# A change to a kernel

A Trainium2 kernel in Tile. Each change is traced through the code before it is run; then its result is given, and at the end why.

## The inputs

From the reference program:

~~~python
D_MODEL = 1024
BATCH = 1
SEQ = 128
DEPTH = 1
DEC_BATCH = 1
DEC_SEQ = 1024
PAST_LEN = 128
GRID_W = 64
N_ATT_HEADS = 8
DIFF_HEAD_DIM = 64
V_HEAD_DIM = 2 * DIFF_HEAD_DIM
QK_WIDTH = N_ATT_HEADS * 2 * DIFF_HEAD_DIM
D_ATT = N_ATT_HEADS * V_HEAD_DIM
D_LRU = 1024
N_LRU_BLOCKS = 8
LRU_BLOCK = D_LRU // N_LRU_BLOCKS
CONV_WIDTH = 4
LRU_C = 8.0
D_MIX = D_ATT + D_LRU
SPLITS = (QK_WIDTH, 2 * QK_WIDTH, 2 * QK_WIDTH + D_ATT, 2 * QK_WIDTH + 2 * D_ATT, 2 * QK_WIDTH + 2 * D_ATT + D_LRU)
D_IN_TOTAL = 2 * QK_WIDTH + 2 * D_ATT + 2 * D_LRU
ROPE_BASE = 10000.0
Q_BLOCK = 128
EPS = 1e-6
kernel_name = "hybrid_diffattn_rglru_prefix_step"
_drawn_inputs = setup_inputs
def setup_inputs(seed: int = 0) -> dict:
    key = jax.random.key(seed)
    ks = jax.random.split(key, 32)
    f32 = jnp.float32
    nrm = lambda k, s, sc: jax.random.normal(k, s, f32) * sc
    a0 = jax.random.uniform(ks[20], (DEPTH, 2, D_LRU), f32, 0.9, 0.999)
    s0 = a0 ** (1.0 / LRU_C)
    return {
        "x_prompt": nrm(ks[0], (BATCH, SEQ, D_MODEL), 1.0),
        "x_sample": nrm(ks[1], (DEC_BATCH, DEC_SEQ, D_MODEL), 1.0),
        "cache_k": nrm(ks[2], (DEC_BATCH, DEPTH, PAST_LEN, N_ATT_HEADS, 2 * DIFF_HEAD_DIM), 1.0),
        "cache_v": nrm(ks[3], (DEC_BATCH, DEPTH, PAST_LEN, N_ATT_HEADS, V_HEAD_DIM), 1.0),
        "state_lru": nrm(ks[4], (DEC_BATCH, DEPTH, 2, D_LRU), 0.5),
        "c": nrm(ks[5], (DEC_BATCH, D_MODEL), 1.0),
        "c_ctx": nrm(ks[6], (D_MODEL,), 1.0),
        "w_ada": nrm(ks[7], (DEPTH, D_MODEL, 3 * D_MODEL), 0.5 * D_MODEL ** -0.5),
        "b_ada": nrm(ks[8], (DEPTH, 3 * D_MODEL), 0.02),
        "g_pre": 1.0 + nrm(ks[9], (DEPTH, D_MODEL), 0.02),
        "w_in": nrm(ks[10], (DEPTH, D_MODEL, D_IN_TOTAL), D_MODEL ** -0.5),
        "lambda_q1": nrm(ks[11], (DEPTH, DIFF_HEAD_DIM), 0.1),
        "lambda_k1": nrm(ks[12], (DEPTH, DIFF_HEAD_DIM), 0.1),
        "lambda_q2": nrm(ks[13], (DEPTH, DIFF_HEAD_DIM), 0.1),
        "lambda_k2": nrm(ks[14], (DEPTH, DIFF_HEAD_DIM), 0.1),
        "g_subln": 1.0 + nrm(ks[15], (DEPTH, V_HEAD_DIM), 0.02),
        "conv_w": nrm(ks[16], (DEPTH, CONV_WIDTH, D_LRU), CONV_WIDTH ** -0.5),
        "conv_b": nrm(ks[17], (DEPTH, D_LRU), 0.02),
        "w_rgate": nrm(ks[18], (DEPTH, 2, N_LRU_BLOCKS, LRU_BLOCK, LRU_BLOCK), LRU_BLOCK ** -0.5),
        "b_rgate": nrm(ks[19], (DEPTH, 2, D_LRU), 0.02),
        "w_igate": nrm(ks[21], (DEPTH, 2, N_LRU_BLOCKS, LRU_BLOCK, LRU_BLOCK), LRU_BLOCK ** -0.5),
        "b_igate": nrm(ks[22], (DEPTH, 2, D_LRU), 0.02),
        "lru_lambda": jnp.log(s0) - jnp.log1p(-s0),
        "w_out": nrm(ks[23], (DEPTH, D_MIX, D_MODEL), D_MIX ** -0.5),
        "g_post": 1.0 + nrm(ks[24], (DEPTH, D_MODEL), 0.02),
    }
def setup_inputs(seed=0):
    import zlib
    import numpy as np
    out = dict(_drawn_inputs(seed))
    spreads = {}
    factors = {'cache_k': 8.0,
     'cache_v': 8.0,
     'state_lru': 3.653,
     'g_pre': 2.991,
     'lambda_q1': 3.533,
     'lambda_k1': 8.0,
     'lambda_q2': 8.0,
     'lambda_k2': 8.0,
     'g_subln': 26.343,
     'b_rgate': 8.0,
     'b_igate': 7.495,
     'g_post': 22.65}
    for name, (base, spread) in spreads.items():
        noise = np.random.default_rng([zlib.crc32(name.encode()), seed]).standard_normal(out[name].shape)
        drawn = base * np.exp(spread * noise) if base else spread * noise
        out[name] = __import__('jax').numpy.asarray(drawn.astype(out[name].dtype))
    for name, factor in factors.items():
        out[name] = (out[name] * factor).astype(out[name].dtype)
    return out
~~~

## The kernel

This version passes the check below. Parts that the changes do not touch are left out, as marked.

~~~python
from contextlib import ExitStack
import numpy as np
import concourse.bass as bass
import concourse.tile as tile
from concourse import mybir
from concourse._compat import with_exitstack
from concourse.masks import make_identity
F32 = mybir.dt.float32
F32R = mybir.dt.float32r
F16 = mybir.dt.float16
I32 = mybir.dt.int32
AF = mybir.ActivationFunctionType
ALU = mybir.AluOpType
AX = mybir.AxisListType
PSUM = bass.MemoryType.PSUM
DRAM = bass.MemoryType.DRAM
P = 128
D = 1024
KT = D // P
NH = 8
HD = 64
CTX = 128
LAT = 1024
T = CTX + LAT
CH = 384
NCH = T // CH
KEYS = CTX + LAT
NT = T // P
UW = 1158
# ... lines 30 to 32 left out
SC = 32.0
LAM_INIT = 0.2
GRID_W = 64
GROUPS = [(8, 9, 10, 11), (12, 13, 14, 15), (0, 1, 2, 3), (4, 5)]
AMONG = (1, 2, 3, 4, 5, 6)
# ... lines 38 to 44 stand in the diff
def wt(n):
    return {4: 1.3}.get(n % 9, 1.0)
def _granules():
    out = dict(BEGIN)
    for count, a, b in SPANS:
        done, phase = 0, 0
        for n in range(a, b + 1):
            left = count - done
            want = count * sum(wt(i) for i in range(a, n + 1)) / sum(wt(i) for i in range(a, b + 1)) - done
            first = 1 if phase == 3 else 0
            if n % 9 == 4 and n > 4:
                first = (4 - phase) % 4
                second = 3 if want > first + 1.5 else 0
            elif phase == 0:
                second = 3
            elif phase == 3:
# ... lines 61 to 64 left out
            if n == NTILES - 1:
                first, second = first + second, 0
# ... lines 67 to 77 left out
VEC_OFF = {}
# ... lines 79 to 84 left out
def hybrid_step_kernel(ctx: ExitStack, tc: tile.TileContext, io):
    nc = tc.nc
    V, S, G, PE = nc.vector, nc.scalar, nc.gpsimd, nc.tensor
    const = ctx.enter_context(tc.tile_pool(name="const", bufs=1))
    dr = ctx.enter_context(tc.tile_pool(name="dr", bufs=1, space=DRAM))
    def f(ap):
        return ap.bitcast(F32)
    def move(out, in_):
# ... lines 93 to 98 stand in the diff
        PE.matmul(out, lhsT=ll, rhs=rh, start=False, stop=stop)
    qs = [dr.tile([P, NT, 4, P], F16, name=f"qs{h}") for h in range(NH)]
    ks = dr.tile([P, NH, 2, T + CTX], F16, name="ks")
    vs = [dr.tile([P, 2, 2, 10, P], F16, name=f"vs{i}") for i in range(NH // 2)]
    sgs = [dr.tile([P, T], F32, name=f"sgs{h}") for h in range(NH)]
    mixg = [dr.tile([P, NT, len(g), 2, P] if i < 2 else [P, len(g), 2, T], F32R, name=f"mix{i}")
            for i, g in enumerate(GROUPS)]
    mix = {kt: mixg[i][:, :, j] if i < 2 else mixg[i][:, j] for i, g in enumerate(GROUPS) for j, kt in enumerate(g)}
    gate_d = dr.tile([2, D], F32, name="gate_d")
    ctx.enter_context(tc.manual_schedule())
    vec = const.tile([P, NVEC], F32, name="vec")
    nc.sync.dma_start(out=vec, in_=io["vecs"])
# ... lines 111 to 113 left out
    ident = const.tile([P, P], F32, name="ident")
    onesf = const.tile([P, P], F32, name="onesf")
    epsc = const.tile([P, 1], F32, name="epsc")
    G.memset(onesf, 1.0)
    G.memset(epsc, EPS)
    make_identity(nc, ident)
    epsh = const.tile([P, NH], F32, name="epsh")
    lam = const.tile([P, 1], F32, name="lam")
# ... lines 122 to 127 stand in the diff
    stout = const.tile([P, 16], F32, name="stout")
    sc1 = const.tile([P, 2, KT], F32, name="sc1")
    sh1 = const.tile([P, 2, KT], F32, name="sh1")
    cs = const.tile([P, KT, 2], F32, name="cs")
    picks = const.tile([P, 2, 2], F32, name="picks")
    pick = const.tile([P, 2, 2], F32R, name="pick")
    G.memset(picks, 0.0)
    for w in range(2):
        G.memset(picks[:, w, w:w + 1], 1.0)
    V.tensor_copy(out=pick, in_=picks)
    def newton(k, x, y, t):
        yi = y.bitcast(I32)
        if k == 1:
            V.tensor_scalar(out=yi, in0=x.bitcast(I32), scalar1=0x7FFFFFFF, scalar2=1, op0=ALU.bitwise_and,
                            op1=ALU.logical_shift_right)
        elif k == 2:
            V.tensor_scalar(out=yi, in0=yi, scalar1=-1, scalar2=0x5EF759DF, op0=ALU.mult, op1=ALU.add)
        elif k % 3 == 0:
            V.tensor_tensor(out=t, in0=y, in1=y, op=ALU.mult)
        elif k % 3 == 1:
            V.tensor_tensor(out=t, in0=t, in1=x, op=ALU.mult)
# ... lines 149 to 154 stand in the diff
    wo_raws = {}
    def load_wo(kt, half):
        if half and kt in (6, 7):
            if kt == 6:
                wo_raws["last"] = kp.tile([P, 2, 512], F32, tag="vt", name="wor67")
# ... lines 160 to 162 left out
        nc.sync.dma_start(out=wo_raws[kt, half], in_=io["w_out"][kt * P:(kt + 1) * P, half * 512:(half + 1) * 512])
    wos = {}
    def split_wo(kt, half, eng=G):
        wh = kp.tile([P, 512], F32R, tag="woh", name=f"woh{kt}_{half}", bufs=8)
        wl = kp.tile([P, 512], F32R, tag="wol", name=f"wol{kt}_{half}", bufs=8)
        S.copy(out=wh, in_=wo_raws[kt, half])
        split_lo(eng, wl, wo_raws[kt, half], wh)
# ... lines 170 to 174 left out
    def load_v(h):
        vts[h] = kp.tile([P, 2, 10, P], F16, tag="vt", name=f"vt{h}")
        nc.sync.dma_start(out=vts[h], in_=vs[h // 2][:, h % 2])
    def load_q(n):
        h, i = tiles[n]
        qts[h, i] = kp.tile([P, 4, P], F16, tag="qt", name=f"qt{h}_{i}", bufs=5)
# ... lines 181 to 185 left out
        move(out=lts[g, t].rearrange("p k s c -> p (k s) c"), in_=src.rearrange("p k s c -> p (k s) c"))
    with ExitStack() as pa:
        psa = pa.enter_context(tc.tile_pool(name="psa", bufs=1, space=PSUM))
        def big(name):
            return psa.tile([P, 3, 512], F32, tag="big", name=name)
# ... lines 191 to 198 stand in the diff
            order.append((20 + n // 2, n % 2))
            if n in AMONG:
                h = AMONG.index(n)
                order.append((12 + h // 2, h % 2))
            if n + 1 < NH:
                order.append((16 + (n + 1) // 2, (n + 1) % 2))
        for pr in range(4):
            order += [(b + pr, m) for b in ((0, 4, 8) if pr else (0, 8, 4)) for m in range(2)]
# ... lines 207 to 233 stand in the diff
        def tick():
# ... lines 235 to 267 stand in the diff
            V.tensor_tensor(out=cs, in0=cs, in1=cond, op=ALU.mult)
            V.tensor_scalar(out=gsub, in0=vcol("g_subln"), scalar1=LAM_INIT - 1.0, scalar2=None, op0=ALU.mult)
            def softplus():
                z, az, ez, s_, s2, pz = (sp.tile([P, 16], F32, name=f"sp{i}") for i in range(6))
                V.tensor_scalar(out=z, in0=vcol("lru_lambda"), scalar1=-1.0, scalar2=None, op0=ALU.mult)
                V.tensor_tensor(out=az, in0=z, in1=vcol("lru_lambda"), op=ALU.min)
                S.activation(out=ez, in_=az, func=AF.Exp)
                V.tensor_scalar(out=s_, in0=ez, scalar1=2.0, scalar2=None, op0=ALU.add)
                V.reciprocal(out=s_, in_=s_)
                V.tensor_tensor(out=s_, in0=s_, in1=ez, op=ALU.mult)
                V.tensor_tensor(out=s2, in0=s_, in1=s_, op=ALU.mult)
                V.memset(pz, 1.0 / 17.0)
                for n in range(15, 0, -2):
                    V.tensor_tensor(out=pz, in0=pz, in1=s2, op=ALU.mult)
                    V.tensor_scalar(out=pz, in0=pz, scalar1=1.0 / n, scalar2=None, op0=ALU.add)
                V.tensor_tensor(out=pz, in0=pz, in1=s_, op=ALU.mult)
                V.tensor_scalar(out=z, in0=z, scalar1=0.0, scalar2=None, op0=ALU.max)
                V.scalar_tensor_tensor(out=z, in0=pz, scalar=2.0, in1=z, op0=ALU.mult, op1=ALU.add)
                V.tensor_scalar(out=spn, in0=z, scalar1=-8.0, scalar2=None, op0=ALU.mult)
                V.tensor_scalar(out=spp, in0=z, scalar1=8.0, scalar2=None, op0=ALU.mult)
            softplus()
# ... lines 289 to 311 stand in the diff
                for i in range(4):
                    PE.transpose(t4[:, i], modr[half, part][:, i * P:(i + 1) * P], ident[0:2, 0:2])
                kk = part * 8 + half * 4
                V.tensor_tensor(out=modT[:, kk:kk + 4], in0=t4,
                                in1=vec[:, ba + kk:ba + kk + 4].unsqueeze(2).to_broadcast([P, 4, 2]), op=ALU.add)
            def scales(half):
                k0 = half * 4
                for w in range(2):
# ... lines 320 to 325 stand in the diff
            def modulate(k, eng=V, hi=S):
                for w, a, b in ((1, 0, CTX), (0, CTX, T)):
                    if eng is V:
                        V.tensor_scalar(out=xt[k][:, a:b], in0=xt[k][:, a:b], scalar1=sc1[:, w, k:k + 1],
                                        scalar2=sh1[:, w, k:k + 1], op0=ALU.mult, op1=ALU.add)
                    else:
                        S.activation(out=xt[k][:, a:b], in_=xt[k][:, a:b], func=AF.Identity, scale=sc1[:, w, k:k + 1],
                                     bias=sh1[:, w, k:k + 1])
                if hi is S:
                    S.copy(out=hTh[k], in_=xt[k])
# ... lines 336 to 410 stand in the diff
            lprod = lamv[:, 0::2, :]
            lsum = const.tile([P, 2], F32, name="lsum")
            nsc = const.tile([P, 1], F32, name="nsc")
            def use():
                V.tensor_tensor(out=lprod, in0=lamv[:, 0::2, :], in1=lamv[:, 1::2, :], op=ALU.mult)
                V.tensor_reduce(out=lsum, in_=lprod, axis=AX.X, op=ALU.add)
                S.activation(out=lsum, in_=lsum, func=AF.Exp)
                V.tensor_tensor(out=lam, in0=lsum[:, 0:1], in1=lsum[:, 1:2], op=ALU.subtract)
                V.tensor_scalar(out=lam, in0=lam, scalar1=LAM_INIT, scalar2=None, op0=ALU.add)
# ... lines 420 to 422 left out
                V.reciprocal(out=nsc, in_=nsc)
# ... lines 424 to 427 left out
        lp = lp_.enter_context(tc.tile_pool(name="lp", bufs=2, reuse_waits="tile"))
        cw0 = VEC_OFF["conv_w"][0]
        cb0 = VEC_OFF["conv_b"][0]
        xp = [lp.tile([P, UW + 3], F32, tag="xp", name=f"xp{i}") for i in range(2)]
        for t_ in xp:
            G.memset(t_[:, 0:1], 0.0)
            G.memset(t_[:, 129:131], 0.0)
# ... lines 435 to 445 stand in the diff
            u = lp.tile([P, UW], F32, tag="u", name=f"u{n}")
            V.tensor_scalar(out=u, in0=x_[:, 0:UW], scalar1=vec[:, cw0 + n:cw0 + n + 1],
                            scalar2=vec[:, cb0 + n:cb0 + n + 1], op0=ALU.mult, op1=ALU.add)
            for j in range(1, 4):
                V.scalar_tensor_tensor(out=u, in0=x_[:, j:j + UW], scalar=vec[:, cw0 + 8 * j + n:cw0 + 8 * j + n + 1],
                                       in1=u, op0=ALU.mult, op1=ALU.add)
            uh = lp.tile([P, UW], F32R, tag="uh", name=f"uh{n}", bufs=1)
            S.copy(out=uh, in_=u)
            blk[n] = {"u": u, "uh": uh}
        def load_gw(n):
            gw = lp.tile([P, 4, P], F32, tag="gw", name=f"gw{n}", bufs=1)
            nc.sync.dma_start(out=gw[:, 0:2], in_=io["w_rgate"][:, n].rearrange("d p c -> p d c"))
            nc.sync.dma_start(out=gw[:, 2:4], in_=io["w_igate"][:, n].rearrange("d p c -> p d c"))
            blk["gw", n] = gw
        def round_gw(n):
            gwh = lp.tile([P, 4, P], F32R, tag="gwh", name=f"gwh{n}", bufs=1)
# ... lines 462 to 471 left out
        def gate(n, d, kind):
# ... lines 473 to 478 left out
            b0 = VEC_OFF["b_igate" if kind else "b_rgate"][0] + 8 * d + n
# ... lines 480 to 504 left out
        def scan(n, d):
# ... lines 506 to 508 left out
            s0 = VEC_OFF["state_lru"][0] + sidx
            step = 1 if d == 0 else -1
            for b0, b1, init in ((0, CTX, 0.0), (ULAT, ULAT + LAT, vec[:, s0:s0 + 1])):
                V.tensor_tensor_scan(out=h_[:, b0:b1][:, ::step], data0=a_[:, b0:b1][:, ::step],
# ... lines 513 to 527 stand in the diff
        def mixed(n):
            sg, hf = blk[n]["sg"], blk[n]["w", 0]
            for a, b, o in ((0, CTX, 0), (CTX, T, ULAT - CTX)):
                V.tensor_tensor(out=sg[:, a:b], in0=sg[:, a:b], in1=hf[:, a + o:b + o], op=ALU.mult)
        def mix_split(n):
            sg = blk[n]["sg"]
            mh = lp.tile([P, T], F32R, tag="a", name=f"lmh{n}")
            ml = lp.tile([P, T], F32R, tag="a", name=f"lml{n}")
            V.tensor_copy(out=mh, in_=sg)
            split_lo(V, ml, sg, mh)
            blk[n]["mix"] = (mh, ml)
# ... lines 539 to 552 stand in the diff
                    blk["q0"] = lp.tile([P, T + CTX], F32, tag="u", name="qfq0")
                qk_chunk(0, 0, blk["q0"], j)
        def qk_chunk(which, h, t_, j):
# ... lines 556 to 563 stand in the diff
        for n in range(NH):
            p = n - 1
            round_gw(n)
            if p >= 0:
# ... lines 568 to 576 left out
                gated(p, 1)
            gaccs = []
            for j in range(NCH):
                acc = small(f"g{n}_{j}")
# ... lines 581 to 595 stand in the diff
            asg = None
            if n in AMONG:
                h = AMONG.index(n)
                haccs = []
                for j in range(NCH):
                    acc = small(f"ga{h}_{j}")
# ... lines 602 to 615 stand in the diff
            gate(n, 0, 0)
            next_chunk(n, 0)
            if p >= 0:
                mixed(p)
# ... lines 620 to 627 left out
        def finish_state():
            nc.sync.dma_start(out=io["o_state"], in_=stout)
# ... lines 630 to 639 left out
        cosT = lp.tile([P, LAT], F32, tag="uh", name="cosT", bufs=1)
# ... lines 641 to 652 left out
        def qk_block(which, h):
            name = f"{'qk'[which]}{h}"
            w_ = T + CTX if which else T
            first = (which, h) == (0, 0)
            t_ = blk["q0"] if first else lp.tile([P, T + CTX], F32, tag="u", name=f"qf{name}")
            unit = qksc[:, which, h:h + 1]
            d = {}
            def squares():
                d["sq"] = lp.tile([P, 1], F32, tag="qsq", name=f"sq{name}")
                junk = lp.tile([P, T + CTX], F32, tag="a", name=f"j{name}")
                S.activation(out=junk[:, :w_], in_=t_[:, :w_], func=AF.Square, accum_out=d["sq"])
            def context_keys():
                tp = small(f"ktp{h}")
                PE.transpose(tp[:, :P], t_[:, :CTX], ident)
                ko = lp.tile([P, P], F32, tag="ko", name=f"ko{h}")
                S.copy(out=ko, in_=tp[:, :P])
                nc.sync.dma_start(out=io["o_k"][:, h * P:(h + 1) * P], in_=ko)
# ... lines 670 to 683 stand in the diff
                rope(t_, name)
            def halves():
                d["hl"] = lp.tile([P, 2, T + CTX], F16, tag="w", name=f"hl{name}")
                hi, lo = (d["hl"][:, x, :w_] for x in range(2))
                S.activation(out=hi, in_=t_[:, :w_], func=AF.Copy, scale=unit)
                V.scalar_tensor_tensor(out=lo, in0=t_[:, :w_], scalar=unit, in1=hi, op0=ALU.mult, op1=ALU.subtract)
            def send():
                for part in range(2):
                    for mp in range(2):
                        half = d["hl"][64 * mp:64 * mp + 64, part]
                        if which:
                            r = 64 * (mp ^ part)
                            nc.sync.dma_start(out=ks[r:r + 64, h, mp], in_=half)
                        else:
                            for r in (slice(0, 64), slice(64, 128)):
                                nc.sync.dma_start(out=qs[h][r, :, 2 * part + mp],
# ... lines 700 to 716 left out
        def v_block(pr):
            vf = [lp.tile([P, 10, P], F32, tag="gs0", name=f"vf{pr}_{m}") for m in range(2)]
            vmx = lp.tile([P, 2, 10], F32, tag="vmx", name=f"vmx{pr}")
            for m in range(2):
                nc.sync.dma_start(out=vf[m][:, 9], in_=io["cache_v"][:, (2 * pr + m) * P:(2 * pr + m + 1) * P])
            def vmax(t):
                for m in range(2):
                    V.tensor_reduce(out=vmx[:, m, t:t + 1], in_=vf[m][:, t], axis=AX.X, op=ALU.max, apply_absolute_value=True)
            hi, lo = wts[place[8 + pr, 0] // 2]
            for t in range(NT):
                acc = small(f"v{pr}_{t}")
                a3 = acc[:, :2 * P].rearrange("p (m c) -> p m c", m=2)
                c = slice(t * P, (t + 1) * P)
# ... lines 730 to 742 stand in the diff
            V.tensor_reduce(out=vm, in_=vmx, axis=AX.X, op=ALU.max)
            vr = lp.tile([2, 1], F32, tag="vr", name=f"vr{pr}")
            vb = lp.tile([2, P], F32, tag="vb", name=f"vb{pr}")
            sgv = lp.tile([P, 2], F32, tag="sgv", name=f"sgv{pr}")
            def peak():
                tp = small(f"vmt{pr}")
                PE.transpose(tp[0:2, :P], vm, ident)
                V.tensor_reduce(out=vr, in_=tp[0:2, :P], axis=AX.X, op=ALU.max)
                V.tensor_scalar(out=vr, in0=vr, scalar1=2.0 ** -100, scalar2=None, op0=ALU.max)
                V.tensor_scalar(out=vr.bitcast(I32), in0=vr.bitcast(I32), scalar1=0x7F800000, scalar2=None,
                                op0=ALU.bitwise_and)
                V.reciprocal(out=vr, in_=vr)
                V.tensor_scalar(out=vb, in0=onesf[0:2], scalar1=vr, scalar2=VSC, op0=ALU.mult, op1=ALU.mult)
            def spread():
                tp = small(f"vmu{pr}")
                PE.transpose(tp[:, 0:2], vb, ident[0:2, 0:2])
# ... lines 759 to 778 left out
        def gate_step(i):
            half, k = divmod(i, KT)
            c = slice(half * 512, (half + 1) * 512)
            if k % 2 == 0:
                grow["raw"] = lp.tile([P, 2, 512], F32, tag="sg", name=f"gwa{i}")
                nc.sync.dma_start(out=grow["raw"], in_=io["w_ada"][k * P:(k + 2) * P, 2 * D + half * 512:2 * D + half * 512 + 512]
                                  .rearrange("(k p) c -> p k c", p=P))
            raw = grow["raw"][:, k % 2]
            def add():
# ... lines 788 to 794 left out
            def split(w):
                s_ = grow["sum"][w]
                both = grow["hl"] = lp.tile([P, 2, 512], F32R, tag="gw", name=f"ghl{half}{w}", bufs=1)
                S.copy(out=both[:, 0], in_=s_)
                split_lo(V, both[:, 1], s_, both[:, 0])
            def total(w):
                if w == 0:
                    grow["acc"] = small(f"gacc{half}")
                acc = grow["acc"]
# ... lines 804 to 806 left out
            def bias():
                acc = grow["acc"]
# ... lines 809 to 820 left out
        for i in range(2 * KT):
            after(20 + 3 * i, (lambda i=i: gate_step(i)))
        for pr in range(NH // 2):
            for m in range(2):
                qk_block(0, 2 * pr + m)
            if pr == 0:
                v_block(pr)
            for m in range(2):
                qk_block(1, 2 * pr + m)
            if pr:
                v_block(pr)
        def g_block(pool, h):
            gaccs = []
            for j in range(NCH):
                acc = small(f"ga{h}_{j}")
# ... lines 836 to 845 stand in the diff
            tick()
        lp_.close()
        kp = ctx.enter_context(tc.tile_pool(name="kp", bufs=2, side="right", reuse_waits="tile"))
        gp_ = pa.enter_context(tc.tile_pool(name="gp", bufs=1, reuse_waits="tile"))
# ... lines 850 to 856 left out
        after(2, lambda: [split_wo(kt, 0, V if kt % 2 else G) for kt in GROUPS[0][:2]])
        after(3, lambda: [split_wo(kt, 0, V if kt % 2 else G) for kt in GROUPS[0][2:]])
# ... lines 859 to 869 left out
    with ExitStack() as pb:
        psb = pb.enter_context(tc.tile_pool(name="psb", bufs=2, space=PSUM, reuse_waits="tile"))
        kb = pb.enter_context(tc.tile_pool(name="kb", bufs=1, reuse_waits="tile"))
# ... lines 873 to 876 left out
        def small(name, tag):
            return psb.tile([P, 512], F32, tag=tag, name=name, bufs=1)
# ... lines 879 to 897 left out
        def out_evac(po, first, t, half, shared=False):
# ... lines 899 to 918 left out
        def scores(n, mp, between=None):
# ... lines 920 to 927 left out
            total = d["sm"] if mp else kqs[h][:, i:i + 1]
# ... lines 929 to 931 left out
            unit = back[:, h:h + 1]
# ... lines 933 to 976 left out
        def pv(n):
# ... lines 978 to 983 left out
            acc = small(f"pv{n}", "pv")
# ... lines 985 to 996 left out
        def gates(h):
            heads[h]["sg"] = kb.tile([P, T], F32, tag="x2", name=f"sga{h}")
# ... lines 999 to 1010 left out
        def scale(h):
# ... lines 1012 to 1015 left out
        def turn_use(out, h, j):
            sg = heads[h]["sg"][:, j * CH:(j + 1) * CH].rearrange("p (i c) -> p i c", i=3)
            V.scalar_tensor_tensor(out=sg, in0=out, scalar=gsub, in1=sg, op0=ALU.mult, op1=ALU.mult)
        def store(h, eng, mo, c):
            sg = heads[h]["sg"][:, c]
# ... lines 1021 to 1171 left out
        def gate_rows():
# ... lines 1173 to 1175 left out
            gb["junk"] = kp.tile([P, D], F32, tag="vt", name="junk")
# ... lines 1177 to 1211 left out
        bank = {"i": 0}
        def whole_unit(t, half, ready=None):
# ... lines 1214 to 1220 left out
        def last_tile(t, before_):
# ... lines 1222 to 1227 left out
            for x, (half, a, b) in enumerate(pieces):
                po = small(f"last{x}", ("po", "pv")[x]) if x < 2 else big(f"last{x}")[:, 0]
                c = slice(half * 512 + a, half * 512 + b)
                acc = acc_o[t][:, c]
# ... lines 1232 to 1288 left out
def _rope_tables():
    half = HD // 2
    nf = half // 2
    inv = (np.float32(10000.0) ** (-np.arange(nf, dtype=np.float32) * np.float32(2.0) / np.float32(half))).astype(np.float32)
# ... lines 1293 to 1304 left out
def _layouts(inputs):
# ... lines 1306 to 1315 left out
    xT = np.concatenate([xp, xs], axis=0).T.reshape(KT, P, T).transpose(1, 0, 2)
# ... lines 1317 to 1334 left out
def kernel(**inputs):
# ... lines 1336 to 1340 left out
    arrays, io = {}, {}
    for name, arr in host.items():
        arrays[f"in_{name}_dram"] = arr
        io[name] = nc.dram_tensor(f"in_{name}_dram", arr.shape, mybir.dt.from_np(arr.dtype), kind="ExternalInput").ap()
    for name, shape in _OUTS:
        io[name] = nc.dram_tensor(f"out_{name}_dram", shape, F32, kind="ExternalOutput").ap()
# ... lines 1347 to 1353 left out
~~~

## The check

Each version is built for the chip and then run in the instruction-level simulator with its race detector on. The run must end, and the outputs must be finite and agree with the reference within bounds. A version can fail by a data race, a semaphore race, a deadlock, NaN or inf, wrong values, a read of memory that it has not written, or a refusal by the build. The simulator fills memory that was never written with NaN and refuses most reads of bytes that still belong to an earlier tile. Tile gives a tile its slot at its first write; tiles of one tag take their slots in the order in which the code first writes them, while other ready work may be reordered; a deadlock over slots is found when the kernel is built.

## Change 1, to the kernel above

~~~diff
--- before.py
+++ after.py
@@ -38,7 +38,6 @@
 LAG = 4
 EVERY = 1
 NTILES = NH * NT
-BYPOOL = (0, 1, 2, 5)
 SOLO = 5
 BEGIN = {0: (4, 0), 1: (0, 4), 2: (4, 0), 3: (4, 4)}
 SPANS = ((124, 4, 48), (72, 49, 71))
@@ -93,6 +92,8 @@
         nc.sync.dma_start(out=f(out), in_=f(in_))
     def split_lo(eng, lo, val, hi):
         eng.tensor_tensor(out=lo, in0=val, in1=f(hi), op=ALU.subtract)
+    def split_lo16(eng, lo, val, hi):
+        eng.tensor_tensor(out=lo, in0=val, in1=hi, op=ALU.subtract)
     def mm3(out, lh, ll, rh, rl, start, stop):
         PE.matmul(out, lhsT=lh, rhs=rh, start=start, stop=False)
         PE.matmul(out, lhsT=lh, rhs=rl, start=False, stop=False)
@@ -122,6 +123,10 @@
     lsig = const.tile([P, 1], F32, name="lsig")
     qksc = const.tile([P, 2, NH], F32, name="qksc")
     back = const.tile([P, NH], F32, name="back")
+    uh = const.tile([P, 2], F32, name="uh")
+    wsq = const.tile([P, 48], F32, name="wsq")
+    wunit = const.tile([P, 48], F32, name="wunit")
+    winv = const.tile([P, 48], F32, name="winv")
     gsub = const.tile([P, 1], F32, name="gsub")
     spn = const.tile([P, 16], F32, name="spn")
     spp = const.tile([P, 16], F32, name="spp")
@@ -149,6 +154,13 @@
         else:
             V.scalar_tensor_tensor(out=y, in0=t, scalar=1.5, in1=y, op0=ALU.add, op1=ALU.mult)
     NEWTON = range(1, 12)
+    def power_of_two(out, total):
+        V.tensor_scalar(out=out, in0=total, scalar1=2.0 ** -60, scalar2=None, op0=ALU.max)
+        bits = out.bitcast(I32)
+        V.tensor_scalar(out=bits, in0=bits, scalar1=0x7FFFFFFF, scalar2=1, op0=ALU.bitwise_and,
+                        op1=ALU.logical_shift_right)
+        V.tensor_scalar(out=bits, in0=bits, scalar1=-1, scalar2=0x663759DF, op0=ALU.mult, op1=ALU.add)
+        V.tensor_scalar(out=bits, in0=bits, scalar1=0x7F800000, scalar2=None, op0=ALU.bitwise_and)
     tiles = [(h, i) for h in range(NH - 1) for i in range(NT)] + [(NH - 1, i) for i in (3, 4, 5, 6, 7, 8, 1, 2, 0)]
     NTL = len(tiles)
     kts, vts, qts, ots, kqs, st = {}, {}, {}, {}, {}, {}
@@ -191,8 +203,8 @@
         def small(name):
             return psa.tile([P, 512], F32, tag="small", name=name, bufs=5)
         hp = pa.enter_context(tc.tile_pool(name="hp", bufs=1))
-        hTh = [hp.tile([P, T], F32R, name=f"hTh{k}") for k in range(KT)]
-        hTl = [hp.tile([P, T], F32R, name=f"hTl{k}") for k in range(KT)]
+        hTh = [hp.tile([P, T], F16, name=f"hTh{k}") for k in range(KT)]
+        hTl = [hp.tile([P, T], F16, name=f"hTl{k}") for k in range(KT)]
         wp = pa.enter_context(tc.tile_pool(name="wp", bufs=2))
         order = [(16, 0)]
         for n in range(NH):
@@ -207,27 +219,53 @@
         order += [(12 + h // 2, h % 2) for h in range(len(AMONG), NH)]
         place = {x: i for i, x in enumerate(order)}
         raws, wts = {}, {}
-        cnt = {"load": 0, "split": 0, "tick": 0}
+        cnt = {"load": 0, "square": 0, "unit": 0, "cast": 0, "tick": 0}
+        junk = wp.tile([P, KT, P], mybir.dt.bfloat16, name="wjunk", bufs=1)
         def w_load():
             i = cnt["load"]
             if i < len(order):
                 pair, m = order[i]
-                raws[i] = wp.tile([P, KT, P], F32, tag="wraw", name=f"wraw{i}", bufs=2)
+                raws[i] = wp.tile([P, KT, P], F32, tag="wraw", name=f"wraw{i}", bufs=4)
                 nc.sync.dma_start(out=raws[i], in_=io["w_in"][2 * pair + m])
                 cnt["load"] += 1
-        def w_split():
-            i = cnt["split"]
-            if i < len(order):
-                if i % 2 == 0:
-                    wts[i // 2] = tuple(wp.tile([P, 2, KT, P], F32R, tag=t, name=f"{t}{i // 2}") for t in ("whi", "wlo"))
-                hi, lo = wts[i // 2]
-                S.copy(out=hi[:, i % 2], in_=raws[i])
-                split_lo(G, lo[:, i % 2], raws[i], hi[:, i % 2])
-                cnt["split"] += 1
-                w_load()
-        def w_next(pair, m):
-            while cnt["split"] < min(len(order), place[pair, m] + 3):
-                w_split()
+        def w_square():
+            i = cnt["square"]
+            S.activation(out=junk, in_=raws[i], func=AF.Square, accum_out=wsq[:, i:i + 1])
+            cnt["square"] += 1
+        def w_unit(bank):
+            i = cnt["unit"]
+            total = bank[:, 400 + i:401 + i]
+            PE.matmul(total, lhsT=onesf, rhs=wsq[:, i:i + 1], start=True, stop=True)
+            power_of_two(wunit[:, i:i + 1], total)
+            cnt["unit"] += 1
+            return i
+        def w_back(i):
+            V.tensor_tensor(out=winv[:, i:i + 1], in0=wunit[:, i:i + 1], in1=uh[:, 0:1], op=ALU.mult)
+            V.reciprocal(out=winv[:, i:i + 1], in_=winv[:, i:i + 1])
+        def w_hi():
+            i = cnt["cast"]
+            if i % 2 == 0:
+                wts[i // 2] = tuple(wp.tile([P, 2, KT, P], F16, tag=t, name=f"{t}{i // 2}") for t in ("whi", "wlo"))
+            S.activation(out=wts[i // 2][0][:, i % 2], in_=raws[i], func=AF.Copy, scale=wunit[:, i:i + 1])
+            cnt["cast"] += 1
+            return i
+        def w_lo(i):
+            hi, lo = wts[i // 2]
+            V.scalar_tensor_tensor(out=lo[:, i % 2], in0=raws[i], scalar=wunit[:, i:i + 1], in1=hi[:, i % 2], op0=ALU.mult,
+                                   op1=ALU.subtract)
+            w_load()
+        def w_ahead(p, bank):
+            while cnt["cast"] < min(len(order), p + 3):
+                w_lo(w_hi())
+            while cnt["unit"] < min(len(order), p + 4):
+                w_back(w_unit(bank))
+            while cnt["square"] < min(len(order), p + 5):
+                w_square()
+        def w_next(pair, m, bank):
+            w_ahead(place[pair, m], bank)
+        def inv(pair, m):
+            i = place[pair, m]
+            return winv[:, i:i + 1]
         later = {}
         def after(d, fn):
             later.setdefault(cnt["tick"] + d, []).append(fn)
@@ -235,33 +273,33 @@
             cnt["tick"] += 1
             for fn in later.pop(cnt["tick"], []):
                 fn()
-        def chunk(acc, pair, m, j, k0=0, k1=KT):
+        def chunk(acc, pair, m, j, ks_=range(KT), first=True, end=True):
             i = place[pair, m]
             hi, lo = wts[i // 2]
             c = slice(j * CH, (j + 1) * CH)
-            for k in range(k0, k1):
-                mm3(acc[:, :CH], hi[:, i % 2, k], lo[:, i % 2, k], hTh[k][:, c], hTl[k][:, c], k == 0, k == KT - 1)
+            for k in ks_:
+                mm3(acc[:, :CH], hi[:, i % 2, k], lo[:, i % 2, k], hTh[k][:, c], hTl[k][:, c], first and k == ks_[0],
+                    end and k == ks_[-1])
         with ExitStack() as stp:
             sp = stp.enter_context(tc.tile_pool(name="sp", bufs=1))
             sw = stp.enter_context(tc.tile_pool(name="sw", bufs=2))
             wa, modr = {}, {}
-            def load_wa(half, part, b0=0, b1=4):
+            def load_wa(half, part, b):
                 c = part * D + half * 512
-                for b in range(b0, b1):
-                    raw = sw.tile([P, 2, 512], F32, tag="wa", name=f"wa{half}{part}{b}", bufs=8)
-                    nc.sync.dma_start(out=raw, in_=io["w_ada"][b * 256:(b + 1) * 256, c:c + 512]
-                                      .rearrange("(k p) c -> p k c", p=P))
-                    wa[half, part, b] = raw
-            load_wa(0, 1)
-            load_wa(0, 0, 0, 2)
+                raw = sw.tile([P, 2, 512], F32, tag="wa", name=f"wa{half}{part}{b}", bufs=8)
+                nc.sync.dma_start(out=raw, in_=io["w_ada"][b * 256:(b + 1) * 256, c:c + 512]
+                                  .rearrange("(k p) c -> p k c", p=P))
+                wa[half, part, b] = raw
             xt = [sp.tile([P, T], F32, name=f"xt{k}") for k in range(KT)]
-            for k in range(KT):
-                nc.sync.dma_start(out=xt[k], in_=io["xT"][:, k])
-            load_wa(0, 0, 2, 4)
-            w_load()
-            load_wa(1, 1)
-            load_wa(1, 0)
-            w_load()
+            what = {"A": (0, 1), "B": (0, 0), "C": (1, 1), "D": (1, 0)}
+            for x in "A0 A1 w A2 A3 D0 D1 x0 B0 x1 x2 B1 x3 x4 B2 x5 C0 x6 x7 D2 D3 B3 C1 C2 C3 w w w".split():
+                if x == "w":
+                    w_load()
+                elif x[0] == "x":
+                    k = int(x[1])
+                    nc.sync.dma_start(out=xt[k], in_=io["xT"][:, k])
+                else:
+                    load_wa(*what[x[0]], int(x[1]))
             ca, cb = VEC_OFF["cond"]
             cond = vec[:, ca:cb].rearrange("p (k w) -> p k w", w=2)
             S.activation(out=cs, in_=cond, func=AF.Sigmoid)
@@ -289,23 +327,36 @@
             ba = VEC_OFF["b_ada"][0]
             gp = vcol("g_pre")
             rb = big("rb")
-            modp = small("modp")
-            modps = {(0, 1): modp, (0, 0): modp, (1, 1): modp}
+            modps = {}
+            for x in "AB":
+                modps[what[x]] = small(f"modp{x}")
+            modps[1, 1], modps[1, 0] = modps[0, 1], modps[0, 0]
             ssq = small("ssq")
             modT = sp.tile([P, 16, 2], F32, name="modT")
             qsum = sp.tile([P, T], F32, name="qsum")
             xc = sp.tile([P, NT], F32, name="xc0")
             yc = sp.tile([P, NT], F32, name="yc0")
             tcol = sp.tile([P, NT], F32, name="tc0")
-            def mod(half, part, b0=0, b1=4):
-                modp = modps[half, part]
-                for b in range(b0, b1):
-                    raw = wa.pop((half, part, b))
-                    for i in range(2):
-                        PE.matmul(modp[0:2], lhsT=cs[:, 2 * b + i], rhs=raw[:, i], start=b == 0 and i == 0,
-                                  stop=b == 3 and i == 1)
+            def mod(half, part, b):
+                raw = wa.pop((half, part, b))
+                for i in range(2):
+                    PE.matmul(modps[half, part][0:2], lhsT=cs[:, 2 * b + i], rhs=raw[:, i], start=b == 0 and i == 0,
+                              stop=b == 3 and i == 1)
+            dsum = [sp.tile([P, 512], F32, name=f"dsum{w}") for w in range(2)]
+            def mod_add(half, part, b):
+                raw = wa.pop((half, part, b))
+                for i in range(2):
+                    for w, s_ in enumerate(dsum):
+                        if b == 0 and i == 0:
+                            V.tensor_scalar(out=s_, in0=raw[:, i], scalar1=cs[:, 0, w:w + 1], scalar2=None, op0=ALU.mult)
+                        else:
+                            V.scalar_tensor_tensor(out=s_, in0=raw[:, i], scalar=cs[:, 2 * b + i, w:w + 1], in1=s_,
+                                                   op0=ALU.mult, op1=ALU.add)
+            def mod_total(half, part):
+                for w in range(2):
+                    PE.matmul(modps[half, part][0:2], lhsT=picks[:, w], rhs=dsum[w], start=w == 0, stop=w == 1)
             def mod_rows(half, part):
-                rows = modr[half, part] = sw.tile([2, 512], F32, tag="rows", name=f"rows{half}{part}", bufs=1)
+                rows = modr[half, part] = sw.tile([2, 512], F32, tag="rows", name=f"rows{half}{part}", bufs=2)
                 S.copy(out=rows, in_=modps[half, part][0:2])
             def mod_turn(half, part):
                 t4 = ssq[:, 16:24].rearrange("p (i c) -> p i c", i=4)
@@ -320,6 +371,19 @@
                     V.scalar_tensor_tensor(out=sc1[:, w, k0:k0 + 4], in0=modT[:, 8 + k0:12 + k0, w], scalar=1.0,
                                            in1=gp[:, k0:k0 + 4], op0=ALU.add, op1=ALU.mult)
                     V.tensor_copy(out=sh1[:, w, k0:k0 + 4], in_=modT[:, k0:k0 + 4, w])
+            hsq = sp.tile([P, 2], F32, name="hsq")
+            hs2 = sp.tile([P, 2, 2, KT // 2], F32, name="hs2")
+            def bounds(half):
+                a, b = (x[:, :, half * 4:half * 4 + 4] for x in (sc1, sh1))
+                V.scalar_tensor_tensor(out=hs2[:, 0], in0=a, scalar=float(D), in1=a, op0=ALU.mult, op1=ALU.mult)
+                V.tensor_tensor(out=hs2[:, 1], in0=b, in1=b, op=ALU.mult)
+                V.tensor_reduce(out=hsq[:, half:half + 1], in_=hs2, axis=AX.XYZ, op=ALU.add)
+            def unit_h():
+                for half in range(2):
+                    PE.matmul(ssq[:, 40:41], lhsT=onesf, rhs=hsq[:, half:half + 1], start=half == 0, stop=half == 1)
+                power_of_two(uh[:, 0:1], ssq[:, 40:41])
+                for x in (sc1, sh1):
+                    V.tensor_scalar(out=x, in0=x, scalar1=uh[:, 0:1], scalar2=None, op0=ALU.mult)
             def normed(k):
                 V.tensor_tensor(out=xt[k].rearrange("p (j c) -> p j c", j=3), in0=xt[k].rearrange("p (j c) -> p j c", j=3),
                                 in1=rb[:, :, :CH], op=ALU.mult)
@@ -336,75 +400,83 @@
                 else:
                     V.tensor_copy(out=hTh[k], in_=xt[k])
             def h_lo(k):
-                split_lo(G if k in BYPOOL else V, hTl[k], xt[k], hTh[k])
+                split_lo16(V, hTl[k], xt[k], hTh[k])
             def sqsum(k):
                 sq = qsum if k == 0 else sw.tile([P, T], F32, tag="sq", name=f"sq{k}", bufs=2)
                 S.activation(out=sq, in_=xt[k], func=AF.Square)
                 if k:
                     V.tensor_tensor(out=qsum, in0=qsum, in1=sq, op=ALU.add)
-            mod(0, 1)
+            A, B, C, D_ = (what[x] for x in "ABCD")
+            for b in range(4):
+                mod(*A, b)
+            w_square()
+            w_unit(ssq)
+            w_lo(w_hi())
+            mod_rows(*A)
+            mod_turn(*A)
+            for b in range(2):
+                mod_add(*D_, b)
             for k in range(KT):
                 sqsum(k)
-                if k == 2:
-                    mod_rows(0, 1)
-            mod(0, 0, 0, 2)
-            mod_turn(0, 1)
-            mod(0, 0, 2, 4)
-            mod_rows(0, 0)
+            for b in range(3):
+                mod(*B, b)
+            mod_add(*D_, 2)
             for t in range(NT):
                 PE.matmul(ssq[:, t:t + 1], lhsT=qsum[:, t * P:(t + 1) * P], rhs=onesf[:, 0:1], start=True, stop=True)
             V.tensor_scalar(out=xc, in0=ssq[:, :NT], scalar1=-0.5 / D, scalar2=-0.5 * EPS, op0=ALU.mult, op1=ALU.add)
             for k in NEWTON:
                 newton(k, xc, yc, tcol)
-            mod(1, 1, 0, 1)
-            mod_turn(0, 0)
+            mod(*B, 3)
             for t in range(NT):
                 PE.matmul(rb[:, t // 3, (t % 3) * P:(t % 3 + 1) * P], lhsT=yc[:, t:t + 1].to_broadcast([P, P]), rhs=ident,
                           start=True, stop=True)
+            mod_rows(*B)
+            mod_add(*D_, 3)
+            mod(*C, 0)
+            mod_turn(*B)
             scales(0)
-            w_split()
-            mod(1, 1, 1, 4)
-            normed(0)
-            modulate(0)
-            normed(1)
-            modulate(1, S)
-            normed(2)
+            bounds(0)
+            mod(*C, 1)
+            mod_total(*D_)
+            mod_rows(*D_)
+            for k in range(4):
+                normed(k)
+            mod(*C, 2)
+            mod_turn(*D_)
+            mod(*C, 3)
+            w_square()
+            w_square()
+            mod_rows(*C)
+            for k in range(4, 6):
+                normed(k)
+            w_unit(ssq)
+            w_unit(ssq)
+            mod_turn(*C)
+            scales(1)
+            bounds(1)
+            unit_h()
+            for k in range(6, KT):
+                normed(k)
+            one = w_hi()
+            accs = [small(f"x0_{j}") for j in range(NCH)]
+            ks_ = [0, 1, 7, 2, 3, 4, 5, 6]
+            modulate(0, hi=V)
             h_lo(0)
-            mod_rows(1, 1)
-            accs = [small(f"x0_{j}") for j in range(NCH)]
-            modps[1, 0] = accs[2]
-            mod(1, 0, 0, 2)
-            modulate(2)
+            for k in range(1, 7):
+                modulate(k, S)
+            for i in range(3):
+                w_back(i)
             h_lo(1)
-            normed(3)
-            h_lo(2)
-            mod_turn(1, 1)
-            modulate(3, S)
-            normed(4)
-            mod(1, 0, 2, 4)
-            normed(5)
-            h_lo(3)
-            mod_rows(1, 0)
-            normed(6)
-            normed(7)
-            chunk(accs[0], 16, 0, 0, 0, 2)
-            mod_turn(1, 0)
-            scales(1)
-            chunk(accs[0], 16, 0, 0, 2, 4)
-            chunk(accs[1], 16, 0, 1, 0, 4)
-            chunk(accs[2], 16, 0, 2, 0, 4)
-            modulate(4, hi=V)
-            modulate(5, S)
-            h_lo(4)
-            h_lo(5)
-            modulate(6, hi=V)
-            modulate(7, S)
+            modulate(7, hi=V)
+            h_lo(7)
+            for k in range(2, 6):
+                h_lo(k)
+            w_lo(one)
             h_lo(6)
-            h_lo(7)
-            w_split()
-            for k in range(4, KT):
+            for x, k in enumerate(ks_):
                 for j in range(NCH):
-                    chunk(accs[j], 16, 0, j, k, k + 1)
+                    chunk(accs[j], 16, 0, j, [k], x == 0, x == KT - 1)
+            w_ahead(0, ssq)
         def weight():
             lamv = lp.tile([P, 4, HD], F32, tag="lamv", name="lamv", bufs=1)
             nc.sync.dma_start(out=lamv, in_=io["lamv"].to_broadcast([P, 4, HD]))
@@ -435,11 +507,10 @@
             G.memset(t_[:, 1155:UW + 3], 0.0)
         def x_evac(n, j, acc):
             x_ = xp[n % 2]
-            if j == 0:
-                S.copy(out=x_[:, 1:1 + CTX], in_=acc[:, :CTX])
-                S.copy(out=x_[:, 131:131 + CH - CTX], in_=acc[:, CTX:CH])
-            else:
-                S.copy(out=x_[:, 131 + j * CH - CTX:131 + (j + 1) * CH - CTX], in_=acc[:, :CH])
+            unit = inv(16 + n // 2, n % 2)
+            a = j * CH - CTX
+            for o, b, c in ((1, 0, CTX), (131, CTX, CH)) if j == 0 else ((131 + a, 0, CH),):
+                S.activation(out=x_[:, o:o + c - b], in_=acc[:, b:c], func=AF.Copy, scale=unit)
         blk = {}
         def conv(n):
             x_ = xp[n % 2]
@@ -513,15 +584,16 @@
                                      data1=i_[:, b0:b1][:, ::step], initial=init, op0=ALU.mult, op1=ALU.add)
             e0 = CTX - 1 if d == 0 else 0
             V.tensor_copy(out=stout[:, sidx:sidx + 1], in_=h_[:, e0:e0 + 1])
-        def silu(pool, tag, name, accs):
+        def silu(pool, tag, name, accs, unit):
             sg = pool.tile([P, T], F32, tag=tag, name=name) if tag else pool
             for j in range(NCH):
-                S.activation(out=sg[:, j * CH:(j + 1) * CH], in_=accs[j][:, :CH], func=AF.Sigmoid)
+                S.activation(out=sg[:, j * CH:(j + 1) * CH], in_=accs[j][:, :CH], func=AF.Sigmoid, scale=unit)
             return sg
-        def silu_mult(sg, accs):
+        def silu_mult(sg, accs, unit):
             for j in range(NCH):
                 c = slice(j * CH, (j + 1) * CH)
-                V.tensor_tensor(out=sg[:, c], in0=accs[j][:, :CH], in1=sg[:, c], op=ALU.mult)
+                V.scalar_tensor_tensor(out=sg[:, c], in0=accs[j][:, :CH], scalar=unit, in1=sg[:, c], op0=ALU.mult,
+                                       op1=ALU.mult)
         def both(n):
             hf, hb = blk[n]["w", 0], blk[n]["w", 1]
             V.tensor_tensor(out=hf[:, :ULAT + LAT], in0=hf[:, :ULAT + LAT], in1=hb[:, :ULAT + LAT], op=ALU.add)
@@ -539,14 +611,14 @@
         def mix_send(n):
             for i, m in enumerate(blk.pop(n)["mix"]):
                 move(out=mix[KT + n][:, :, i], in_=m.rearrange("p (t c) -> p t c", t=NT))
-        def qk_evac(t_, which, j, acc):
-            S.activation(out=t_[:, j * CH:(j + 1) * CH], in_=acc[:, :CH], func=AF.Copy, scale=1.0 if which else HD ** -0.5)
+        def qk_evac(t_, which, h, j, acc):
+            S.activation(out=t_[:, j * CH:(j + 1) * CH], in_=acc[:, :CH], func=AF.Copy, scale=inv(4 * which + h // 2, h % 2))
         def next_chunk(n, j):
             if n + 1 < NH:
                 acc = small(f"x{n + 1}_{j}")
                 chunk(acc, 16 + (n + 1) // 2, (n + 1) % 2, j)
                 if j == 0:
-                    w_next(16 + (n + 1) // 2, (n + 1) % 2)
+                    w_next(16 + (n + 1) // 2, (n + 1) % 2, acc)
                 x_evac(n + 1, j, acc)
             else:
                 if j == 0:
@@ -556,8 +628,8 @@
             acc = small(f"{'qk'[which]}{h}_{j}")
             chunk(acc, 4 * which + h // 2, h % 2, j)
             if j == 0:
-                w_next(4 * which + h // 2, h % 2)
-            qk_evac(t_, which, j, acc)
+                w_next(4 * which + h // 2, h % 2, acc)
+            qk_evac(t_, which, h, j, acc)
         load_gw(0)
         for j in range(NCH):
             x_evac(0, j, accs[j])
@@ -581,15 +653,15 @@
                 chunk(acc, 20 + n // 2, n % 2, j)
                 gaccs.append(acc)
                 if j == 0:
-                    w_next(20 + n // 2, n % 2)
+                    w_next(20 + n // 2, n % 2, acc)
                     if n + 1 < NH:
                         load_gw(n + 1)
             if p >= 0:
                 roots(p)
-            sg = silu(lp, "sg", f"lsg{n}", gaccs)
+            sg = silu(lp, "sg", f"lsg{n}", gaccs, inv(20 + n // 2, n % 2))
             if p >= 0:
                 driven(p, 0)
-            silu_mult(sg, gaccs)
+            silu_mult(sg, gaccs, inv(20 + n // 2, n % 2))
             blk[n]["sg"] = sg
             if p >= 0:
                 scan(p, 0)
@@ -602,14 +674,14 @@
                     chunk(acc, 12 + h // 2, h % 2, j)
                     haccs.append(acc)
                     if j == 0:
-                        w_next(12 + h // 2, h % 2)
+                        w_next(12 + h // 2, h % 2, acc)
                 asg = lp.tile([P, T], F32, tag="sga", name=f"sg{h}", bufs=1)
-                silu(asg, None, None, haccs)
+                silu(asg, None, None, haccs, inv(12 + h // 2, h % 2))
             if p >= 0:
                 driven(p, 1)
                 scan(p, 1)
             if asg is not None:
-                silu_mult(asg, haccs)
+                silu_mult(asg, haccs, inv(12 + h // 2, h % 2))
                 nc.sync.dma_start(out=sgs[h], in_=asg)
             if p >= 0:
                 both(p)
@@ -670,14 +742,10 @@
             def power():
                 tp = small(f"un{name}")
                 PE.matmul(tp[:, 0:1], lhsT=onesf, rhs=d["sq"], start=True, stop=True)
-                V.tensor_scalar(out=unit, in0=tp[:, 0:1], scalar1=2.0 ** -60, scalar2=None, op0=ALU.max)
-                ui = unit.bitcast(I32)
-                V.tensor_scalar(out=ui, in0=ui, scalar1=0x7FFFFFFF, scalar2=1, op0=ALU.bitwise_and,
-                                op1=ALU.logical_shift_right)
-                V.tensor_scalar(out=ui, in0=ui, scalar1=-1, scalar2=0x663759DF, op0=ALU.mult, op1=ALU.add)
-                V.tensor_scalar(out=ui, in0=ui, scalar1=0x7F800000, scalar2=None, op0=ALU.bitwise_and)
+                power_of_two(unit, tp[:, 0:1])
                 if which:
-                    V.tensor_tensor(out=back[:, h:h + 1], in0=unit, in1=qksc[:, 0, h:h + 1], op=ALU.mult)
+                    V.scalar_tensor_tensor(out=back[:, h:h + 1], in0=unit, scalar=HD ** 0.5, in1=qksc[:, 0, h:h + 1],
+                                           op0=ALU.mult, op1=ALU.mult)
                     V.reciprocal(out=back[:, h:h + 1], in_=back[:, h:h + 1])
             def turned():
                 power()
@@ -730,13 +798,13 @@
                 for k in range(KT):
                     mm3(a3, hTh[k][:, c], hTl[k][:, c], hi[:, :, k], lo[:, :, k], k == 0, k == KT - 1)
                 for m in range(2):
-                    S.copy(out=vf[m][:, t], in_=acc[:, m * P:(m + 1) * P])
+                    S.activation(out=vf[m][:, t], in_=acc[:, m * P:(m + 1) * P], func=AF.Copy, scale=inv(8 + pr, m))
                 vmax(t)
                 if t == 0:
                     for m in range(2):
                         nc.sync.dma_start(out=io["o_v"][:, (2 * pr + m) * P:(2 * pr + m + 1) * P], in_=vf[m][:, 0])
                 if t in (0, 4):
-                    w_next(8 + pr, t // 4)
+                    w_next(8 + pr, t // 4, acc)
                 tick()
             vmax(9)
             vm = lp.tile([P, 2], F32, tag="vm", name=f"vm{pr}")
@@ -836,10 +904,10 @@
                 chunk(acc, 12 + h // 2, h % 2, j)
                 gaccs.append(acc)
                 if j == 0:
-                    w_next(12 + h // 2, h % 2)
+                    w_next(12 + h // 2, h % 2, acc)
                 tick()
-            sg = silu(pool, "sg", f"sg{h}", gaccs)
-            silu_mult(sg, gaccs)
+            sg = silu(pool, "sg", f"sg{h}", gaccs, inv(12 + h // 2, h % 2))
+            silu_mult(sg, gaccs, inv(12 + h // 2, h % 2))
             after(1, lambda: (nc.scalar if h == NH - 1 else nc.sync).dma_start(out=sgs[h], in_=sg))
         g_block(lp, len(AMONG))
         for _ in range(3):
~~~

### Trace

1. The diff, in order.
- `BYPOOL` is dropped; `split_lo16` is added (fp16 `hi`, no bitcast).
- Const tiles `uh`, `wsq`, `wunit`, `winv` are added; `power_of_two` is factored out.
- `hTh`/`hTl` become F16. `wraw` goes from 2 to 4 slots. `w_split` becomes the pipeline `w_square`, `w_unit`, `w_back`, `w_hi`, `w_lo`, driven by `w_ahead`. A bf16 `junk` is added.
- `chunk` takes a k list with `first`/`end`.
- The `wa` load order changes; part D is summed on VectorE in `mod_add`, then by PE matmuls in `mod_total`. `rows` gets 2 slots. `bounds` and `unit_h` are added.
- The opening sequence is reordered.
- Evacuations take `inv(...)` as scale; `w_next` gets a PSUM bank; `back` absorbs `HD ** 0.5`.

2. PSUM slots. `small` has 5 slots and `big` takes 3 banks, so all 8 banks are in use. The opening tiles are `modpA`, `modpB`, `ssq`, `x0_0`, `x0_1`, and `x0_2` makes a sixth. Could `x0_2` wait for ever? It needs a released slot. `modpA` is last read by `mod_rows(*C)`, which comes before the chunk loop. `g0_0` and `g0_1` then need two more released slots: `modpB` is last read by `mod_rows(*D_)` and `ssq` is last used in `w_ahead(0, ssq)`, both earlier. No cycle.

3. Accumulation flags. The Trainium skill's PSUM page says a `first_mm` matmul clears the bits of the whole bank over the written quadrants, leaving data alone. `w_unit` starts a one-column group at `bank[:, 400+i]`. With i up to 47 the column is at most 447, within 512 and beyond the 384 columns of `acc[:, :CH]`. Is a group open in that bank? In `next_chunk`, `qk_chunk` and the g loops, `chunk(acc, ...)` has finished all k before `w_next(..., acc)`. In `v_block` the k loop is finished too. In `ssq`, the two matmuls of `unit_h` to column 40 are adjacent on PE, and the other `ssq` uses are single matmuls or transposes. Closed by this order.

4. The shared modulation banks. C reuses A's bank: `mod(*C, 0)` comes after `mod_rows(*A)`. D reuses B's: `mod_total(*D_)` comes after `mod_rows(*B)`. `picks[:, w]` is a [P, 2] stationary operand with a one in column w, so the sum of `dsum[w]` lands in row w and adds zero to the other. Values agree.

5. The `wa` slots, 8 of them. The order is A0 A1 A2 A3 D0 D1 B0 B1, then B2 reusing A0's slot, C0 A1's, D2 A2's, D3 A3's, B3 D0's, C1 D1's, C2 B0's, C3 B1's. The consumers A0..A3, D0, D1, then all of x, B0..B2, D2 need nothing queued behind an item they free: x0..x7 and D2 wait only on A's slots, and B3 waits on D0, consumed right after A. No deadlock there. The four `w` loads fill the four `wraw` slots with raws 0 to 3.

6. Space. `hTh`/`hTl` go from 16 × 4608 to 16 × 2304 bytes, and `whi`/`wlo` from 4 × 8192 to 4 × 4096. Additions are 8192 for `wraw`, 2048 for `junk`, 4096 for `dsum`, 2048 for `rows` and small columns. The net is a reduction.

7. Scaling. `power_of_two` turns a sum of squares into a power of two near its inverse root; `uh` is folded into `sc1`/`sh1`, and `winv` is 1/(wunit·uh). `w_back` reads `uh`: the first calls, `for i in range(3): w_back(i)`, come after `unit_h()`. Writer before reader there.

8. The weight pipeline's counters, by hand. Each column of `wsq` has one printed writer, `accum_out=wsq[:, i:i + 1]` in `w_square`; no memset of `wsq` is printed, in contrast with `epsc` and `onesf`.
- After A: `w_square()` gives square=1 (column 0); `w_unit(ssq)` gives unit=1; `w_lo(w_hi())` gives cast=1 and loads raw 4.
- After `mod(*C, 3)`: two `w_square()` calls give square=3 (columns 1, 2).
- After `mod_rows(*C)`: two `w_unit(ssq)` calls give unit=3, reading columns 1 and 2.
- `one = w_hi()` gives cast=2; `w_lo(one)` later loads raw 5.

9. Then `w_ahead(0, ssq)` with p=0. The first loop runs `while cnt["cast"] < 3`: one trip with i=2, which reads `wunit[:, 2:3]`, written. The second loop runs `while cnt["unit"] < 4`: unit is 3, so one trip with i=3. `w_unit` issues `PE.matmul(total, lhsT=onesf, rhs=wsq[:, 3:4], ...)`. Has column 3 been written? square stands at 3, so only columns 0 to 2 have. The third loop, `while cnt["square"] < 5`, runs squares 3 and 4, but after the unit loop in program order.

10. Could scheduling place the square first? The read of column 3 is traced before the write, so the tracked dependency is write-after-read, which keeps `w_square` for i=3 behind the matmul. Could another call supply column 3? `w_next` calls come later, and the remaining printed `w_square` calls are all inside `w_ahead`. The count is fixed and there is no branch on data.

11. Is this a steady-state offset? At p=1, cast goes to 4, unit to 5 (i=4), and square is already 5, so column 4 is written. For every later p, `w_ahead(p-1)` leaves square at p+4, exactly what unit p+3 needs. Only the first call is short, by one square: it expects four and gets three.

12. Consequence. `wsq` is a const tile, so column 3 holds bytes no instruction wrote. The matmul reads all 128 partitions of it; in this simulator that is NaN-filled memory. The result would set `wunit[:, 3:4]`, `winv[:, 3:4]` and the cast of weight tile 3 at p=1, so the read is no dead value.

13. The rest, briefly. `bounds` writes `hs2` whole before the reduce; `hsq` columns 0 and 1 precede `unit_h`. The last trips stop at `len(order)`: eight each of x, g and attention gates plus 24 q/k/v blocks make 48, matching `[P, 48]`. `back` gains sqrt(64)=8, so its reciprocal carries the `HD ** -0.5` that left `qk_evac`.

14. Forecast. The one fault met is the read of `wsq[:, 3:4]` ahead of its only writer in the first `w_ahead`, certain on every schedule. NaN downstream would be its consequence, so the failure is expected as a read of memory that was never written.

Verdict before the run: it reads memory that it has not written, or goes out of bounds (chance of passing: 4 in 100).

### Result

The version read memory that it had not written, or went out of bounds.

~~~text
RuntimeError: Attempt to read data for sbuf tensor wsq_105 (id: 16) accessed memory that's uninitialized
~~~

## Trying a fix

Steps 8 to 11 found this fault: `wsq_105` in the message is the tile `wsq`, whose column 3 the first `w_ahead(0, ssq)` reads with the square count at 3. One more `w_square()` before that call supplies it; every later call is already in step.

~~~diff
--- before.py
+++ after.py
@@ -477,4 +477,5 @@
                 for j in range(NCH):
                     chunk(accs[j], 16, 0, j, [k], x == 0, x == KT - 1)
+            w_square()
             w_ahead(0, ssq)
         def weight():
~~~

The added square writes column 3 from `raws[3]`, the last of the four opening loads, before unit 3 reads it. The third loop then squares only tile 4, so the count still ends at 5, and no space is added. What the early stop may have hidden remains: the fp16 splits, the units and the shared banks have not been compared with the reference. Their printed arithmetic agrees, so a pass is likely. Chance of passing: 85 in 100.

The patched version passed the check.

The run confirms that one more square before the first `w_ahead` is enough for the check; the patched version was not run on a chip. It cures the fault and gives up no part of the change. ScalarE now squares tile 3 before it casts tile 2, where it cast first. The call could also stand beside the two after `mod(*C, 3)`, or the square loop of `w_ahead` could precede its unit loop.

## Why change 1 failed

The deciding rule, that a plain matmul's read of unwritten SBUF bytes is refused, comes from the check and the message. The kernel before the change had no `wsq`: `w_split` rounded and split each weight tile with no sum of squares, so no column had to be filled ahead.

On a chip (not run) the unit would come from stale bytes. A wrong power of two is undone by `winv`, so damage depends on the fp16 range: a column of zeros clamps to 2^-60 and gives a unit of 2^43, which overflows the F16 `whi`. Harm is thus possible and depends on stale memory.

The trace in hindsight. The forecast before the first run was right. Steps 8 and 9 decided it, and step 11's finding that only the first `w_ahead` is one short agrees with the pass after a single added call. Step 7 is wrong on size: the unit is not near the inverse root but about 2^13 to 2^14 times it, since a total of 2^-60 has inverse root 2^30 and `power_of_two` gives 2^43; the counters do not depend on this.

Step 14's NaN downstream was not run, since the simulator stopped at the read. The integer steps and the last mask of `power_of_two` leave a finite power of two in `wunit` even where a NaN goes in, so a NaN could arise downstream only through a wrong unit, such as one that overflows `whi`.

The patched version settles, for the check, the doubts closed in steps 2 to 5 about PSUM slots, shared modulation banks, flags and the `wa` order. Step 2 follows only printed `small` users; the body of `gate` is left out.

To carry over. When a change splits one step into a counted pipeline primed by hand, tally each stage's counter at the first steady-state call and check that the stage it reads from is ahead by the amount the later loops assume.
